# A change to a kernel

A Trainium2 kernel in Tile. Each change is traced through the code before it is run; then its result is given, and at the end why.

## The inputs

From the reference program:

~~~python
D_MODEL = 1024
BATCH = 1
SEQ = 512
DEPTH = 1
SSD_INNER = D_MODEL
SSD_HEAD_DIM = 64
SSD_HEADS = SSD_INNER // SSD_HEAD_DIM
SSD_GROUPS = 4
SSD_STATE = 128
SSD_CHUNK = 128
SSD_CONV = 4
SSD_BC = SSD_GROUPS * SSD_STATE
SSD_CONV_CH = SSD_INNER + 2 * SSD_BC
DT_MIN = 0.001
DT_MAX = 0.1
ATT_HEAD_DIM = 64
ATT_HEADS = D_MODEL // 128
ATT_INNER = ATT_HEADS * ATT_HEAD_DIM
Q_BLOCK = 128
N_GROUPS = 4
EXPERTS_PER_GROUP = 4
N_EXPERTS = N_GROUPS * EXPERTS_PER_GROUP
TOP_K = 2
EXPERT_FF = D_MODEL // 2
IN_SIZES = (SSD_INNER, SSD_CONV_CH, SSD_HEADS, ATT_INNER, ATT_INNER, ATT_INNER, ATT_HEADS, D_MODEL, D_MODEL)
N_IN = sum(IN_SIZES)
N_MOD = 6
DEEPNORM_ALPHA = (2 * DEPTH) ** 0.25
DEEPNORM_BETA = (8 * DEPTH) ** -0.25
LN_EPS = 1e-5
kernel_name = 'hybrid_ssd_fox_hmoe_deepnorm_adaln'
~~~

The reference program's inputs, by name, type and shape:

~~~text
x: float32 [1, 512, 1024]
c: float32 [1, 1024]
w_mod: float32 [1, 1024, 6144]
b_mod: float32 [1, 6144]
w_in: float32 [1, 1024, 6680]
conv_w: float32 [1, 4, 2048]
conv_b: float32 [1, 2048]
dt_bias: float32 [1, 16]
a_log: float32 [1, 16]
d_skip: float32 [1, 16]
ssd_norm_w: float32 [1, 1024]
forget_b: float32 [1, 8]
w_ssd_o: float32 [1, 1024, 1024]
w_att_o: float32 [1, 512, 1024]
w_o: float32 [1, 1024, 1024]
ln1_g: float32 [1, 1024]
ln1_b: float32 [1, 1024]
w_router_group: float32 [1, 1024, 4]
b_router_group: float32 [1, 4]
w_router_expert: float32 [1, 1024, 16]
b_router_expert: float32 [1, 16]
w_gate: float32 [1, 16, 1024, 512]
w_up: float32 [1, 16, 1024, 512]
w_down: float32 [1, 16, 512, 1024]
ln2_g: float32 [1, 1024]
ln2_b: float32 [1, 1024]
~~~

## The kernel

This version passes the check below. Parts that the changes do not touch are left out, as marked.

~~~python
from contextlib import ExitStack, contextmanager
import concourse.bass as bass
import concourse.tile as tile
from concourse import mybir
from concourse.bass import ds
from concourse.masks import make_identity
from concourse._compat import with_exitstack
F32 = mybir.dt.float32
F32R = mybir.dt.float32r
BF16 = mybir.dt.bfloat16
I32 = mybir.dt.int32
AF = mybir.ActivationFunctionType
ALU = mybir.AluOpType
AX = mybir.AxisListType
P = 128
S = 512
D = 1024
NT = S // P
KT = D // P
FF = 512
NE = 16
ALPHA = 2.0 ** 0.25
EPS = 1e-5
NEG = -1.0e30
BIG = 32768.0
UNIT = 512
EVAC = 400
LA, SA = 1, 2
W3 = 4
XS = 3
S0, S1 = 5, 6
AHEAD = [6] * 13
class Chunk:
    def __init__(self, mem, tl, u0, n):
        self.mem, self.tl, self.u0, self.n = mem, tl, u0, n
        self.ap = mem.tiles[tl][:, u0 * UNIT:(u0 + n) * UNIT]
    def v(self, *dims):
        n = 1
        for d in dims:
            n *= d
        a = self.ap[:, :n]
        if len(dims) == 1:
            return a
        if len(dims) == 2:
            return a.rearrange("p (a b) -> p a b", b=dims[1])
        return a.rearrange("p (a b c) -> p a b c", b=dims[1], c=dims[2])
    def free(self):
        self.mem.free(self)
class Mem:
    def __init__(self, pool, name, n_units, dtype, per_tile=4):
        self.tiles, self.state, self.clock, self.name, self.kept, self.packed = [], [], 0, name, 0, False
        while n_units > 0:
            n = min(per_tile, n_units)
            self.tiles.append(pool.tile([P, n * UNIT], dtype, name=f"{name}{len(self.tiles)}"))
            self.state.append([0] * n)
            n_units -= n
    def room(self, n, reserve=0):
        if sum(x is not None for st in self.state for x in st) < n + reserve:
            return False
        return any(None not in st[u:u + n] for st in self.state for u in range(0, len(st) - n + 1, n))
    def alloc(self, n):
        best = None
        for t, st in enumerate(self.state):
            for u in range(0, len(st) - n + 1, n):
                run = st[u:u + n]
                if None in run:
                    continue
                key = (n < 4 and t < self.kept, self.packed and None not in st, max(run), t, u)
                if best is None or key < best:
                    best = key
        if best is None:
            raise RuntimeError(f"{self.name}: no room for {n} units: {self.state}")
        t, u = best[-2:]
        for i in range(u, u + n):
            self.state[t][i] = None
        return Chunk(self, t, u, n)
    def free(self, ch):
        self.clock += 1
        for i in range(ch.u0, ch.u0 + ch.n):
            assert self.state[ch.tl][i] is None
            self.state[ch.tl][i] = self.clock
class Banks:
    def __init__(self, tiles):
        self.tiles, self.i = tiles, 0
    def get(self):
        self.i += 1
        return self.tiles[(self.i - 1) % len(self.tiles)]
@with_exitstack
def hybrid_layer(ctx: ExitStack, tc: tile.TileContext, A, out, dump=None):
    nc = tc.nc
    def dbg(name, ap):
        if dump is not None and name in dump:
            nc.sync.dma_start(dump[name], ap)
    cp = ctx.enter_context(tc.tile_pool(name="cp", bufs=1))
    psp = ctx.enter_context(tc.tile_pool(name="psp", bufs=1, space=bass.MemoryType.PSUM))
    banks = [psp.tile([P, 512], F32, name=f"bank{i}") for i in range(8)]
    mm = Banks(banks[0:3])
    tr = Banks(banks[3:5])
    sc = Banks(banks[5:8])
    FM = Mem(cp, "fm", 46, F32)
    RM = Mem(cp, "rm", 48, F32R)
    FM.kept = 4
# ... lines 103 to 106 left out
    def row_bcast(src, n, off=0):
        return bass.AP(tensor=src.tensor, offset=src.offset + off, ap=[[0, P], [1, n]])
    xts = []
    for i in range(NT):
        c_ = FM.alloc(2)
        nc.sync.dma_start(c_.v(D), x2[i * P:(i + 1) * P, :])
        xts.append(c_)
    rwc = FM.alloc(1)
    rw = rwc.ap[0:112, 0:P]
# ... lines 116 to 120 left out
    ident = cp.tile([P, P], F32, name="ident")
    make_identity(nc, ident)
    itf = cp.tile([P, P], F32, name="itf")
    nc.gpsimd.iota(itf, pattern=[[1, P]], base=0, channel_multiplier=0, allow_small_or_imprecise_dtypes=True)
    pcol = cp.tile([P, 1], F32, name="pcol")
    nc.gpsimd.iota(pcol, pattern=[[1, 1]], base=0, channel_multiplier=1, allow_small_or_imprecise_dtypes=True)
    tri = cp.tile([P, P], F32, name="tri")
    nc.vector.tensor_scalar(tri, itf, pcol, None, op0=ALU.is_ge)
    negm = cp.tile([P, P], F32, name="negm")
    nc.vector.tensor_scalar(negm, itf, pcol, NEG, op0=ALU.is_gt, op1=ALU.mult)
    ones = cp.tile([P, P], F32, name="ones")
    nc.vector.memset(ones, 1.0)
    epsc = cp.tile([P, 1], F32, name="epsc")
    nc.vector.memset(epsc, EPS)
    bias24 = cp.tile([P, 24], F32, name="bias24")
    nc.sync.dma_start(bias24[:, 0:16], row_bcast(A["dt_bias"], 16))
    nc.sync.dma_start(bias24[:, 16:24], row_bcast(A["forget_b"], 8))
    nega = cp.tile([P, 16], F32, name="nega")
    nc.sync.dma_start(nega, row_bcast(A["a_log"], 16))
    dsk = cp.tile([P, 8], F32, name="dsk")
# ... lines 141 to 148 left out
    nc.sync.dma_start(wdf[:, :, 16:24], w_in_k[:, :, 4624:4632])
    colp = tr.get()
    nc.tensor.transpose(colp[:, 0:112], rw, ident[0:112, 0:112])
    cols = cp.tile([P, 112], F32, name="cols")
# ... lines 153 to 155 left out
    ctan = cp.tile([P, KT], F32, name="ctan")
    nc.scalar.activation(ctan, cols[:, 0:8], AF.Tanh, scale=0.5)
    cact = cp.tile([P, KT], F32, name="cact")
    nc.vector.scalar_tensor_tensor(cact, ctan, 1.0, cols[:, 0:8], op0=ALU.add, op1=ALU.mult)
    nc.vector.tensor_scalar(cact, cact, 0.5, None, op0=ALU.mult)
    def ln_stats(src, name):
        st = cp.tile([P, 2, 6], F32, name=f"st_{name}")
        mv = cp.tile([P, 4], F32, name=f"mv_{name}")
        for hf in range(2):
            nc.vector.bn_stats(st[:, hf, :], src[:, hf * 512:(hf + 1) * 512])
        nc.vector.bn_aggr(mv[:, 0:2], st)
        nc.scalar.activation(mv[:, 2:3], mv[:, 1:2], AF.Sqrt, bias=epsc)
        nc.vector.reciprocal(mv[:, 2:3], mv[:, 2:3])
        return mv
# ... lines 170 to 174 left out
    def split(hi, lo, src):
        nc.scalar.copy(hi, src)
        nc.vector.tensor_tensor(lo, src, hi.bitcast(F32), op=ALU.subtract)
    class Stream:
        def __init__(self):
            self.raws, self.parts, self.raw_of = [], [], {}
            self.nload = self.nsplit = self.ntake = 0
            self.load_ahead, self.split_ahead = 3, 2
        def add(self, units, loads, parts):
            for n, part in enumerate(parts):
                self.parts.append((len(self.raws), n == len(parts) - 1) + part)
            self.raws.append((units, loads))
        def load(self, upto, must):
            while self.nload < len(self.raws) and self.nload <= upto:
                units, loads = self.raws[self.nload]
                if self.nload > must and not FM.room(units):
                    return
                raw = FM.alloc(units)
                loads(raw)
                self.raw_of[self.nload] = raw
                self.nload += 1
        def pump(self):
            pos = self.ntake
            while True:
                if self.nsplit < len(self.parts):
                    at = self.parts[self.nsplit][0]
                    self.load(at + self.load_ahead, at if self.nsplit <= pos else -1)
                if self.nsplit >= len(self.parts) or self.nsplit > pos + self.split_ahead:
                    return
                r, last, units, view, shape = self.parts[self.nsplit]
                if r >= self.nload or (self.nsplit > pos and not RM.room(2 * units)):
                    return
                hi = RM.alloc(units)
                if self.nsplit > pos and not RM.room(units):
                    hi.free()
                    return
                lo = RM.alloc(units)
                hv, lv = hi.v(*shape), lo.v(*shape)
                split(hv, lv, view(self.raw_of[r]))
                if last:
                    self.raw_of.pop(r).free()
                self.parts[self.nsplit] = (r, hi, lo, hv, lv)
                self.nsplit += 1
        def take(self):
            self.pump()
            self.ntake += 1
            r = self.parts[self.ntake - 1][1:]
            self.parts[self.ntake - 1] = (self.parts[self.ntake - 1][0],)
            return r
    ws = Stream()
    def add_cols(w, offs, k_tiles=KT):
        wk = w.rearrange("(k p) n -> p k n", p=P)
        n = len(offs)
        def loads(raw):
            r = raw.v(k_tiles, n * P)
            j = 0
            while j < n:
                m = 1
                while j + m < n and offs[j + m] == offs[j] + m * P:
                    m += 1
                nc.sync.dma_start(r[:, :, j * P:(j + m) * P], wk[:, :, offs[j]:offs[j] + m * P])
                j += m
        def view(j):
            return lambda raw: raw.v(k_tiles, n * P)[:, :, j * P:(j + 1) * P]
        u = k_tiles * P // UNIT
        ws.add(u * n, loads, [(u, view(j), (k_tiles, P)) for j in range(n)])
    def rows_of(w, k0, nk):
        return w.rearrange("(k p) n -> p k n", p=P)[:, k0:k0 + nk, :]
    def add_rows(w, k0, nk, n):
        def loads(raw):
            nc.sync.dma_start(raw.v(nk, n), rows_of(w, k0, nk))
        def view(t):
            return lambda raw: raw.v(2, D)[:, t, :]
        ws.add(4, loads, [(2, view(t), (D,)) for t in range(2)])
# ... lines 249 to 262 left out
    for k0 in range(0, KT, 2):
        add_rows(A["w_o"][0], k0, 2, D)
    wg_all, wu_all, wd_all = A["w_gate"][0], A["w_up"][0], A["w_down"][0]
    class Experts:
        def __init__(self, experts, raws, parts):
            self.src = []
            for wg_, wu_, wd_ in experts:
                for w in (wg_, wu_):
                    self.src += [(rows_of(w, k0, 4), 4, FF) for k0 in (0, 4)]
                self.src += [(rows_of(wd_, k0, 2), 2, D) for k0 in (0, 2)]
            self.raws, self.parts = raws, parts
            self.state = (0, 0, 0, 0)
        @property
        def state(self):
            return self.nload, self.nsplit, self.ntake, self.ndrop
        @state.setter
        def state(self, st):
            self.nload, self.nsplit, self.ntake, self.ndrop = st
        def load(self):
            while self.nload < len(self.src) and self.nload - self.nsplit // 2 < len(self.raws):
                src, nk, n = self.src[self.nload]
                nc.sync.dma_start(self.raws[self.nload % len(self.raws)].v(nk, n), src)
                self.nload += 1
        def pump(self, ahead):
            self.load()
            while self.nsplit < min(self.ntake + ahead, 2 * len(self.src), self.ndrop + len(self.parts),
                                    2 * self.nload):
                n = self.nsplit
                hi, lo = self.parts[n % len(self.parts)]
                split(hi, lo, self.raws[n // 2 % len(self.raws)].v(2, D)[:, n % 2, :])
                self.nsplit += 1
                self.load()
        def take(self, ahead):
            self.pump(1 + ahead)
            self.ntake += 1
            assert self.nsplit >= self.ntake, (self.state, len(self.raws), len(self.parts))
            return self.parts[(self.ntake - 1) % len(self.parts)]
        def drop(self):
            self.ndrop += 1
    ew = Experts([(wg_all[e], wu_all[e], wd_all[e]) for e in range(NE)], [], [])
    w_mod_k = w_mod.rearrange("(k p) n -> p k n", p=P)
    modc = cp.tile([P, 16], F32, name="modc")
    def mod_chunk(c0s, accs):
        raws = []
        for c0 in c0s:
            raws.append(FM.alloc(4))
            nc.sync.dma_start(raws[-1].v(KT, 256), w_mod_k[:, :, c0:c0 + 256])
        for k in range(KT):
            for raw, acc in zip(raws, accs):
                r = raw.v(KT, 256)[:, k, :]
                if k == 0:
                    nc.vector.tensor_scalar(acc, r, cact[:, 0:1], None, op0=ALU.mult)
                else:
                    nc.vector.scalar_tensor_tensor(acc, r, cact[:, k:k + 1], acc, op0=ALU.mult, op1=ALU.add)
        for raw in raws:
            raw.free()
    def mm3(pt, whi, wlo, act, nk, ks=None):
        for k in ks if ks is not None else range(nk):
            ah, al = act[k]
            nc.tensor.matmul(pt, whi[:, k, :], ah.ap, start=(k == 0), stop=False)
            nc.tensor.matmul(pt, whi[:, k, :], al.ap, start=False, stop=False)
            nc.tensor.matmul(pt, wlo[:, k, :], ah.ap, start=False, stop=(k == nk - 1))
    acc6 = banks[0:3] + banks[5:8]
    hT = []
    for j in range(4):
        accs = [FM.alloc(1), FM.alloc(1)]
        mod_chunk([D + j * 256, j * 256], [a.v(256) for a in accs])
        for sc_, acc in zip((1, 0), accs):
            pt = tr.get()
            for t in range(2):
                nc.tensor.matmul(pt[:, t:t + 1], acc.v(256)[:, t * P:(t + 1) * P], ones[:, 0:1], start=True, stop=True)
            o = 8 * sc_ + 2 * j
            nc.vector.scalar_tensor_tensor(modc[:, o:o + 2], pt[:, 0:2], float(sc_), cols[:, 8 + o:10 + o],
                                           op0=ALU.add, op1=ALU.add)
            acc.free()
        ws.load(j, -1)
        for k in (2 * j, 2 * j + 1):
            pt = tr.get()
            for i in range(NT):
                nc.tensor.transpose(pt[:, i * P:(i + 1) * P], xts[i].v(D)[:, k * P:(k + 1) * P], ident)
            hi, lo, full = RM.alloc(1), RM.alloc(1), FM.alloc(1)
            nc.scalar.activation(hi.ap, pt, AF.Identity, bias=modc[:, k:k + 1], scale=modc[:, 8 + k:9 + k])
            nc.scalar.activation(full.ap, pt, AF.Identity, bias=modc[:, k:k + 1], scale=modc[:, 8 + k:9 + k])
            nc.vector.tensor_tensor(lo.ap, full.ap, hi.ap.bitcast(F32), op=ALU.subtract)
            dbg(f"hT{k}", full.ap)
            full.free()
            hT.append((hi, lo))
        if j == 0:
            ws.load_ahead, ws.split_ahead = 0, 1
# ... lines 352 to 357 left out
    for c_ in xts:
        c_.free()
    def proj(act, nk):
        hi, lo, hv, lv = ws.take()
        pt = mm.get()
        mm3(pt, hv, lv, act, nk)
        hi.free()
        lo.free()
        return pt
    hp = ExitStack()
    hp.enter_context(tc.high_priority(100000))
    wdr = cp.tile([P, KT, 48], F32R, name="wdr")
# ... lines 370 to 372 left out
    i2 = cp.tile([48, 24], F32, name="i2")
# ... lines 374 to 386 left out
    for nm in ("pre", "npre", "u", "s", "s2", "pl", "sp", "a24", "tot", "dtoe"):
        sm[nm] = cp.tile([P, NT, 24], F32, name=f"sm_{nm}")
# ... lines 389 to 413 left out
    r64 = cp.tile([P, NT, 64], F32, name="r64")
    nc.vector.memset(r64, 0.0)
    nc.vector.tensor_copy(r64[:, :, 0:24], cs)
    fo = cp.tile([P, 8], F32, name="fo")
# ... lines 418 to 437 left out
    self32 = cp.tile([64, 32], F32, name="self32")
    nc.vector.tensor_tensor(self32, ident[0:64, 0:32], ident[0:64, 32:64], op=ALU.add)
    selT = cp.tile([64, 24], F32R, name="selT")
# ... lines 441 to 465 left out
    for hi, lo, _, _ in first:
        hi.free()
        lo.free()
    def proj_in():
        return ready.pop(0) if ready else proj(hT, KT)
    for g in range(4):
# ... lines 472 to 534 left out
        for t in range(2):
            j = 2 * g + t
            Ms = []
            for hh in range(2):
# ... lines 539 to 541 left out
                M = FM.alloc(1)
# ... lines 543 to 550 left out
            E = FM.alloc(1)
# ... lines 552 to 590 left out
    for j in range(8):
        nc.vector.scalar_tensor_tensor(gun[j].ap, gun[j].ap, cols[:, 104 + j:105 + j], ssq.ap,
                                       op0=ALU.mult, op1=ALU.mult)
        hi, lo = RM.alloc(1), RM.alloc(1)
        nc.scalar.copy(hi.ap, gun[j].ap)
        nc.vector.tensor_tensor(lo.ap, gun[j].ap, hi.ap.bitcast(F32), op=ALU.subtract)
        dbg(f"g{j}", gun[j].ap)
        gun[j].free()
        gT.append((hi, lo))
    ssq.free()
    oF = []
    for j in range(4):
# ... lines 603 to 605 left out
        nc.scalar.copy(vv.ap, proj(hT, KT))
        pt = tr.get()
        for c in range(NT):
            nc.tensor.transpose(pt[:, c * P:(c + 1) * P], vv.ap[:, c * P:(c + 1) * P], ident)
# ... lines 610 to 613 left out
        mxs = cp.tile([P, 2, NT, 2], F32, name=f"mxs{j}")
        for hh in range(2):
            h = 2 * j + hh
            hs = slice(hh * 64, (hh + 1) * 64)
            pf = sc.get()
            nc.tensor.matmul(pf, selT[:, 16 + h:17 + h].to_broadcast([64, P]), rowsR, start=True, stop=True)
            nf, nfm = FM.alloc(1), FM.alloc(1)
            nc.scalar.mul(nf.ap, pf, -1.0)
            nc.vector.tensor_tensor(nfm.v(NT, P), nf.v(NT, P), negm[:, None, :].to_broadcast([P, NT, P]), op=ALU.add)
            for i in range(NT):
                w = (i + 1) * P
                ps = sc.get()
                if ps is po:
                    ps = sc.get()
                nc.tensor.matmul(ps[:, 0:w], q.ap[hs, i * P:(i + 1) * P], kk.ap[hs, 0:w], start=True, stop=True)
                L = FM.alloc(1)
                fq = fcs[:, i, h:h + 1]
# ... lines 631 to 636 left out
                sm_ = mxs[:, hh, i, 1:2]
                nc.vector.tensor_reduce(mx, L.ap[:, 0:w], axis=AX.X, op=ALU.max, negate=True)
                nc.scalar.activation(L.ap[:, 0:w], L.ap[:, 0:w], AF.Exp, bias=mx, accum_out=sm_)
                nc.vector.reciprocal(sm_, sm_)
                nc.vector.tensor_scalar(L.ap[:, 0:w], L.ap[:, 0:w], sm_, None, op0=ALU.mult)
                pp = tr.get()
                for c in range(i + 1):
                    nc.tensor.transpose(pp[:, c * P:(c + 1) * P], L.ap[:, c * P:(c + 1) * P], ident)
                L.free()
                PT = FM.alloc(1)
# ... lines 647 to 657 left out
        nc.scalar.copy(o.ap, po)
        dbg(f"o{j}", o.ap)
        oF.append(o)
        for t in (q, kk, vt):
            t.free()
    rowsC.free()
    wr = cp.tile([P, KT, 20], F32, name="wr")
    nc.sync.dma_start(wr[:, :, 0:4], A["w_router_group"][0].rearrange("(k p) n -> p k n", p=P))
    nc.sync.dma_start(wr[:, :, 4:20], A["w_router_expert"][0].rearrange("(k p) n -> p k n", p=P))
    br = cp.tile([P, 20], F32, name="br")
# ... lines 668 to 670 left out
    def mod_row(idx, plus, row, col=None):
        def piece(j):
# ... lines 673 to 675 left out
            bt = cp.tile([1, 256], F32, name=f"bt{idx}_{j}", tag="bt", bufs=2)
            nc.sync.dma_start(bt, b_mod[0:1, idx * D + j * 256:idx * D + (j + 1) * 256])
            nc.vector.tensor_tensor(a[0:1], a[0:1], bt, op=ALU.add)
            pt = tr.get()
            nc.tensor.matmul(pt[:, 0:256], ones, a, start=True, stop=True)
            if col is not None:
                for t in range(2):
                    nc.tensor.matmul(pt[:, 256 + t:257 + t], a[:, t * P:(t + 1) * P], ones[:, 0:1],
                                     start=True, stop=True)
                nc.vector.tensor_scalar(col[:, 2 * j:2 * j + 2], pt[:, 256:258], plus, None, op0=ALU.add)
            nc.vector.tensor_scalar(row[:, j * 256:(j + 1) * 256], pt[:, 0:256], plus, None, op0=ALU.add)
            acc.free()
        todo.extend((lambda j=j: piece(j)) for j in range(4))
    gt1c, gt2c, sc2c, sh2c = (FM.alloc(2) for _ in range(4))
    gt1, gt2, sc2, sh2 = (c_.v(D) for c_ in (gt1c, gt2c, sc2c, sh2c))
    col2 = cp.tile([P, 2, KT], F32, name="col2")
    mod_row(2, 1.0, gt1)
# ... lines 693 to 695 left out
    def some():
        if todo:
            todo.pop(0)()
    ys = []
    for j in range(8):
        pt = proj(gT, KT)
        y = FM.alloc(1)
        nc.scalar.mul(y.ap, pt, 0.5)
        ys.append(y)
        some()
    for hi, lo in gT:
# ... lines 707 to 709 left out
    for j in range(4):
        hi, lo = RM.alloc(1), RM.alloc(1)
        nc.scalar.copy(hi.ap, oF[j].ap)
        nc.vector.tensor_tensor(lo.ap, oF[j].ap, hi.ap.bitcast(F32), op=ALU.subtract)
        oF[j].free()
        oT.append((hi, lo))
    ya = []
    for j in range(8):
        pt = proj(oT, 4)
        y = FM.alloc(1)
        nc.scalar.mul(y.ap, pt, 0.5)
        ya.append(y)
        some()
    for hi, lo in oT:
        hi.free()
        lo.free()
    mg = []
    for j in range(8):
        for y in (ys[j], ya[j]):
# ... lines 729 to 733 left out
        nc.vector.tensor_tensor(ys[j].ap, ys[j].ap, ya[j].ap, op=ALU.add)
        hi, lo = RM.alloc(1), RM.alloc(1)
        nc.scalar.copy(hi.ap, ys[j].ap)
        nc.vector.tensor_tensor(lo.ap, ys[j].ap, hi.ap.bitcast(F32), op=ALU.subtract)
        dbg(f"m{j}", ys[j].ap)
        ys[j].free()
        ya[j].free()
        mg.append((hi, lo))
    for hi, lo in hT:
        hi.free()
        lo.free()
    rtc = [FM.alloc(4), 0]
    def rtile(nm, shape, dt=F32):
        if dt is not F32:
            return cp.tile(shape, dt, name=f"rt_{nm}")
        n = 1
        for d in shape[1:]:
            n *= d
        a = rtc[0].ap[:, rtc[1]:rtc[1] + n]
        rtc[1] += -(-n // 2) * 2
        assert rtc[1] <= 4 * UNIT
        for ax_ in range(len(shape) - 1, 1, -1):
            a = a.rearrange("p (a b) -> p a b", b=shape[ax_]) if ax_ == len(shape) - 1 else \
                a.rearrange("p (a b) c -> p a b c", b=shape[ax_])
        return a
# ... lines 759 to 772 left out
    nc.vector.memset(bigb[:, 0:1], BIG / P)
    while todo:
        some()
    ln1c = FM.alloc(4)
    ln1g, ln1b = (ln1c.v(2, D)[:, t, :] for t in range(2))
    nc.sync.dma_start(ln1g, row_bcast(A["ln1_g"], D))
    nc.sync.dma_start(ln1b, row_bcast(A["ln1_b"], D))
    wo = [ws.take() for _ in range(KT)]
    xrc = [FM.alloc(4) for _ in range(2)]
    xrs = [c_.v(2, D)[:, t, :] for c_ in xrc for t in range(2)]
    for i in range(NT):
        nc.sync.dma_start(xrs[i], x2[i * P:(i + 1) * P, :])
    for _ in range(W3):
        ew.raws.append(FM.alloc(4))
    ew.load()
    lg = rtile("lg", [P, NT, 20])
    gm, m1c, m2c, tmx = (rtile(n, [P, NT]) for n in ("gm", "m1c", "m2c", "tmx"))
    tg, pen = rtile("tg", [P, NT, 4]), rtile("pen", [P, NT, 4])
    t16, em, oh1, oh2, rk = (rtile(n, [P, NT, 16]) for n in ("t16", "em", "oh1", "oh2", "rk"))
    selb = rtile("selb", [P, NT, 16], BF16)
    mm2 = Banks([banks[0], banks[1], banks[2], banks[5]])
    blg, brk = banks[6], banks[7]
    def first_max(mx, src, t, tm, dst=None):
        nc.vector.tensor_reduce(mx, src, axis=AX.X, op=ALU.max)
        nc.vector.scalar_tensor_tensor(t, src, mx, rev[:, 0:t.shape[-1]], op0=ALU.is_equal, op1=ALU.mult)
        nc.vector.tensor_reduce(tm, t, axis=AX.X, op=ALU.max)
        if dst is not None:
            nc.vector.tensor_scalar(dst, t, tm, None, op0=ALU.is_equal)
    def route(i):
        nc.vector.tensor_tensor(lg[:, i, :], blg[:, i * 20:(i + 1) * 20], br, op=ALU.add)
        tm = tmx[:, i:i + 1]
        first_max(gm[:, i:i + 1], lg[:, i, 0:4], tg[:, i, :], tm)
        nc.vector.tensor_scalar(pen[:, i, :], tg[:, i, :], tm, NEG, op0=ALU.not_equal, op1=ALU.mult)
        nc.vector.tensor_tensor(em[:, i, :].rearrange("p (g e) -> p g e", e=4),
                                lg[:, i, 4:20].rearrange("p (g e) -> p g e", e=4),
                                pen[:, i, :].unsqueeze(2).to_broadcast([P, 4, 4]), op=ALU.add)
        first_max(m1c[:, i:i + 1], em[:, i, :], t16[:, i, :], tm, oh1[:, i, :])
        nc.vector.scalar_tensor_tensor(em[:, i, :], oh1[:, i, :], 2.0 * NEG, em[:, i, :], op0=ALU.mult, op1=ALU.add)
        first_max(m2c[:, i:i + 1], em[:, i, :], t16[:, i, :], tm)
        nc.vector.scalar_tensor_tensor(selb[:, i, :], t16[:, i, :], tm, oh1[:, i, :], op0=ALU.is_equal, op1=ALU.add)
    def ranks(i):
        pr = brk[:, i * 16:(i + 1) * 16]
        for c in range(i):
            nc.tensor.matmul(pr, onesb, selb[:, c, :], start=(c == 0), stop=False)
        nc.tensor.matmul(pr, trisb, selb[:, i, :], start=(i == 0), stop=True)
        return nc.vector.scalar_tensor_tensor(rk[:, i, :], pr, 1.0, selb[:, i, :], op0=ALU.add, op1=ALU.mult)
    @contextmanager
    def in_order(engines):
        traced = nc.cur_bb.bb.instructions
        n, prev = len(traced), {}
        yield
        for ins in traced[n:]:
            if ins.engine in engines:
                if ins.engine in prev:
                    tc.add_manual_dep(ins, prev[ins.engine], mybir.DependencyInfo(
                        mybir.DependencyClass.NoSync, mybir.DependencyReason.DATA), reason="in_order")
                prev[ins.engine] = ins.name
    h2s, h2Ts, wps = [None] * NT, [None] * NT, [None] * NT
    def w_o(i):
        wps[i] = [mm2.get(), mm2.get()]
        tsl = slice(i * P, (i + 1) * P)
        for halves in ((0,), (1,)) if i == NT - 1 else ((0, 1),):
            for k in range(KT):
                mh, ml = mg[k]
                wh, wl = wo[k][0:2]
                for sta, mov in ((mh, wh), (mh, wl), (ml, wh)):
                    for hf in halves:
                        nc.tensor.matmul(wps[i][hf], sta.ap[:, tsl], mov.ap[:, hf * 512:(hf + 1) * 512],
                                         start=(k == 0 and sta is mh and mov is wh),
                                         stop=(k == KT - 1 and sta is ml))
    def norms(i):
        r, mv = xrs[i], cp.tile([P, 8], F32, name=f"mv_{i}")
        h2s[i], h2Ts[i] = FM.alloc(2), FM.alloc(2)
        h2, junk = h2s[i].v(D), h2Ts[i].v(D)
        for hf in range(2):
            hs = slice(hf * 512, (hf + 1) * 512)
            nc.vector.tensor_tensor(h2[:, hs], wps[i][hf], gt1[:, hs], op=ALU.mult)
        nc.vector.scalar_tensor_tensor(r, r, ALPHA, h2, op0=ALU.mult, op1=ALU.add, accum_out=mv[:, 0:1])
        for n, (dst, gain, bias, acc) in enumerate(((r, ln1g, ln1b, mv[:, 4:5]), (h2, sc2, sh2, None))):
            m_, v_ = mv[:, 4 * n + 1:4 * n + 2], mv[:, 4 * n + 2:4 * n + 3]
            nc.vector.tensor_scalar(m_, mv[:, 4 * n:4 * n + 1], -1.0 / D, None, op0=ALU.mult)
            nc.scalar.activation(junk, r, AF.Square, bias=m_, accum_out=v_)
            nc.scalar.activation(v_, v_, AF.Sqrt, bias=epsc, scale=1.0 / D)
            if dst is r:
                nc.vector.scalar_tensor_tensor(h2, r, m_, gain, op0=ALU.add, op1=ALU.mult)
            else:
                nc.vector.scalar_tensor_tensor(h2, r, m_, gain, op0=ALU.add, op1=ALU.mult)
            nc.vector.reciprocal(v_, v_)
            if acc is not None:
                nc.vector.scalar_tensor_tensor(dst, h2, v_, bias, op0=ALU.mult, op1=ALU.add, accum_out=acc)
            else:
                nc.vector.scalar_tensor_tensor(dst, h2, v_, bias, op0=ALU.mult, op1=ALU.add)
        nc.sync.dma_start(h2d[i * P:(i + 1) * P, :], h2)
    def logits(i):
        h2T, h2 = h2Ts[i].v(D), h2s[i].v(D)
        for hf in range(2):
            pt = tr.get()
            for k in range(4):
                nc.tensor.transpose(pt[:, k * P:(k + 1) * P], h2[:, (4 * hf + k) * P:(4 * hf + k + 1) * P], ident)
            nc.scalar.copy(h2T[:, hf * 512:(hf + 1) * 512], pt)
        h2s[i].free()
        for k in range(KT):
            nc.tensor.matmul(blg[:, i * 20:(i + 1) * 20], h2T[:, k * P:(k + 1) * P], wr[:, k, :],
                             start=(k == 0), stop=(k == KT - 1))
        h2Ts[i].free()
        keep_x1(i)
    def keep_x1(i):
        r = xrs[i]
        nc.scalar.mul(r, r, ALPHA)
        nc.sync.dma_start(moed[i * P:(i + 1) * P, :], r)
    def last(i, between):
        r = xrs[i]
        h2a, h2b = h2s[i] = FM.alloc(2), FM.alloc(2)
        h2Ts[i] = FM.alloc(2)
        t, h2, h2T = h2a.v(D), h2b.v(D), h2Ts[i].v(D)
        halves = [slice(hf * 512, (hf + 1) * 512) for hf in range(2)]
        st = cp.tile([P, 2, 6], F32, name="st_l")
        mv = cp.tile([P, 4], F32, name="mv_l")
        def stat():
            nc.vector.bn_aggr(mv[:, 0:2], st)
            nc.scalar.activation(mv[:, 2:3], mv[:, 1:2], AF.Sqrt, bias=epsc)
            nc.vector.reciprocal(mv[:, 2:3], mv[:, 2:3])
        for hf, hs in enumerate(halves):
            nc.vector.tensor_tensor(t[:, hs], wps[i][hf], gt1[:, hs], op=ALU.mult)
            nc.vector.scalar_tensor_tensor(r[:, hs], r[:, hs], ALPHA, t[:, hs], op0=ALU.mult, op1=ALU.add)
            nc.vector.bn_stats(st[:, hf, :], r[:, hs])
        stat()
        for hf, hs in enumerate(halves):
            nc.vector.scalar_tensor_tensor(r[:, hs], r[:, hs], mv[:, 0:1], ln1g[:, hs], op0=ALU.subtract, op1=ALU.mult)
            nc.vector.scalar_tensor_tensor(r[:, hs], r[:, hs], mv[:, 2:3], ln1b[:, hs], op0=ALU.mult, op1=ALU.add)
            nc.vector.bn_stats(st[:, hf, :], r[:, hs])
        stat()
        nc.vector.scalar_tensor_tensor(mv[:, 3:4], mv[:, 0:1], -1.0, mv[:, 2:3], op0=ALU.mult, op1=ALU.mult)
        for hf, hs in enumerate(halves):
            nc.scalar.activation(t[:, hs], r[:, hs], AF.Identity, bias=mv[:, 3:4], scale=mv[:, 2:3])
        for hf, hs in enumerate(halves):
            nc.vector.tensor_tensor(h2[:, hs], t[:, hs], sc2[:, hs], op=ALU.mult)
            nc.vector.tensor_tensor(h2[:, hs], h2[:, hs], sh2[:, hs], op=ALU.add)
        nc.sync.dma_start(h2d[i * P:(i + 1) * P, :], h2)
        for hf in range(2):
            pt = tr.get()
            for k in range(4 * hf, 4 * hf + 4):
                nc.tensor.transpose(pt[:, k % 4 * P:(k % 4 + 1) * P], t[:, k * P:(k + 1) * P], ident)
            for k in range(4 * hf, 4 * hf + 4):
                nc.scalar.activation(h2T[:, k * P:(k + 1) * P], pt[:, k % 4 * P:(k % 4 + 1) * P], AF.Identity,
                                     bias=col2[:, 1, k:k + 1], scale=col2[:, 0, k:k + 1])
        between()
        for k in range(KT):
            nc.tensor.matmul(blg[:, i * 20:(i + 1) * 20], h2T[:, k * P:(k + 1) * P], wr[:, k, :],
                             start=(k == 0), stop=(k == KT - 1))
        keep_x1(i)
        for c_ in (h2a, h2b, h2Ts[i]):
            c_.free()
    ET = mybir.EngineType
    def between():
        route(2)
        for i in range(3):
            ranks(i)
    with in_order((ET.PE, ET.DVE, ET.Activation)):
        w_o(0)
        w_o(1)
        norms(0)
        logits(0)
        norms(1)
        w_o(2)
        route(0)
        logits(1)
        ew.raws.append(xrc[0])
        ew.load()
        norms(2)
        w_o(3)
        route(1)
        logits(2)
        last(3, between)
        ew.raws.append(ln1c)
        ew.raws.append(xrc[1])
        ew.load()
        route(3)
        ranks(3)
    for hi, lo in mg:
        hi.free()
        lo.free()
    for t in wo:
        t[0].free()
        t[1].free()
    for c_ in (gt1c, sc2c, sh2c):
        c_.free()
    dbg("lg", lg)
    bg, bua, bub, by0, by1 = banks[0], banks[1], banks[2], banks[5], banks[6]
    tr = Banks([banks[3], banks[4]])
    bix = banks[7]
    RM.packed = True
    xTb = [(RM.alloc(2), RM.alloc(2)) for _ in range(2)]
    hTb = [(RM.alloc(1), RM.alloc(1)) for _ in range(2)]
    while RM.room(4):
        c_ = RM.alloc(4)
        ew.parts.append((c_.ap[:, 0:D], c_.ap[:, D:2 * D]))
    FM.packed = True
    xgb = [FM.alloc(2) for _ in range(2)]
    for c_ in xgb:
        nc.gpsimd.memset(c_.v(D), 0.0)
    yob = [FM.alloc(2) for _ in range(3)]
    sgs = [FM.alloc(1) for _ in range(2)]
    while FM.room(4):
        ew.raws.append(FM.alloc(4))
    ohb = rtile("ohb", [P, 2, NT, P], BF16)
    ohx = rtile("ohx", [P, NT, P], BF16)
    rkx = rtile("rkx", [P, NT])
    ixs = [rtile(f"ix{t}", [P, 1], I32) for t in range(5)]
    gws = [rtile(f"gw{t}", [P, 1]) for t in range(5)]
    def onehots(oh, ranks):
        for c in range(NT):
            nc.vector.tensor_scalar(oh[:, c, :], itb, ranks[:, c:c + 1], None, op0=ALU.is_equal)
    def tokens(t, oh, xg, au, n0=0, n1=5):
        pi = bix[:, 64 + n0:64 + n1]
        nc.tensor.matmul(pi, onesb, bigb[:, n0:n1], start=True, stop=False)
        for c in range(NT):
            nc.tensor.matmul(pi, oh[:, c, :], au(c)[:, n0:n1], start=False, stop=(c == NT - 1))
        if n0 == 0:
            nc.vector.tensor_scalar(ixs[t], bix[:, 64:65], bix[:, 65:66], None, op0=ALU.add)
            nc.gpsimd.indirect_dma_start(out=xg.v(D), out_offset=None, in_=h2d[:, :],
                                         in_offset=bass.IndirectOffsetOnAxis(ap=ixs[t][:, 0:1], axis=0),
                                         bounds_check=S - 1, oob_is_err=False)
        if n1 == 5:
            nc.vector.tensor_reduce(gws[t], bix[:, 66:69], axis=AX.X, op=ALU.add)
    def base_tokens(e, n0=0, n1=5):
        tokens(e % 4, ohb[:, e % 2], xgb[e % 2], lambda c: aux[:, c, e, :], n0, n1)
    def x_split(xg, dst):
        hi, lo = dst
        for hf in range(2):
            pt = tr.get()
            for k in range(4):
                nc.tensor.transpose(pt[:, k * P:(k + 1) * P], xg.v(D)[:, (4 * hf + k) * P:(4 * hf + k + 1) * P], ident)
            sl = slice(hf * 512, (hf + 1) * 512)
            nc.scalar.copy(hi.v(D)[:, sl], pt)
            nc.vector.tensor_tensor(lo.v(D)[:, sl], pt, hi.v(D)[:, sl].bitcast(F32), op=ALU.subtract)
    def gates_of_all():
        ge = rtile("ge", [P, NT, 4])
        nc.vector.tensor_tensor(ge, lg[:, :, 0:4], gm.unsqueeze(2).to_broadcast([P, NT, 4]), op=ALU.subtract)
        nc.scalar.activation(ge, ge, AF.Exp)
        gp, ew, p1, p2 = (rtile(n, [P, NT]) for n in ("gp", "ew", "p1", "p2"))
        nc.vector.tensor_tensor(ew, m2c, m1c, op=ALU.subtract)
        nc.scalar.activation(ew, ew, AF.Exp)
        nc.vector.tensor_tensor(oh2, selb, oh1, op=ALU.subtract)
        nc.vector.tensor_reduce(gp, ge, axis=AX.X, op=ALU.add)
        nc.vector.scalar_tensor_tensor(p1, ew, 1.0, gp, op0=ALU.add, op1=ALU.mult)
        nc.vector.reciprocal(p1, p1)
        nc.vector.tensor_tensor(p2, p1, ew, op=ALU.mult)
        nc.vector.tensor_tensor(oh1, oh1, p1.unsqueeze(2).to_broadcast([P, NT, 16]), op=ALU.mult)
        nc.vector.tensor_tensor(oh2, oh2, p2.unsqueeze(2).to_broadcast([P, NT, 16]), op=ALU.mult)
        gates = rtile("gates", [P, NT, 16])
        nc.vector.tensor_tensor(gates, oh1, oh2, op=ALU.add)
        dbg("gates", gates)
        for t in range(3):
            nc.vector.tensor_copy(aux[:, :, :, 2 + t], gates)
            if t < 2:
                nc.vector.tensor_tensor(gates, gates, aux[:, :, :, 2 + t], op=ALU.subtract)
        base_tokens(0, 2, 5)
    MAXO = 4
    cnt = rtile("cnt", [P, 16])
    cnti = rtile("cnti", [P, 17], I32)
    ext = rtile("ext", [P, 2, 16])
    nov = rtile("nov", [P, 1])
    def counts():
        pc = bix[:, 72:88]
        for c in range(NT):
            nc.tensor.matmul(pc, onesb, selb[:, c, :], start=(c == 0), stop=(c == NT - 1))
        nc.vector.tensor_copy(cnt, pc)
        nc.vector.tensor_copy(cnti[:, 0:16], cnt)
        for b in range(2):
            nc.vector.tensor_scalar(ext[:, b, :], cnt, float((b + 2) * P) + 0.5, None, op0=ALU.is_gt)
        nc.vector.tensor_reduce(nov, ext, axis=AX.XY, op=ALU.add)
        nc.vector.tensor_copy(cnti[:, 16:17], nov)
        dbg("cnt", cnt)
    with in_order((ET.DVE, ET.Activation)):
        onehots(ohb[:, 0], rk[:, :, 0])
        base_tokens(0, 0, 2)
        counts()
        onehots(ohb[:, 1], rk[:, :, 1])
        gates_of_all()
        ew.pump(S0)
        x_split(xgb[0], xTb[0])
        ew.pump(S1)
        base_tokens(1)
        onehots(ohb[:, 0], rk[:, :, 2])
    class Ffn:
        def __init__(self, xT, hT_, sg, yo, ys_):
            self.xh, self.xl = xT[0].v(KT, P), xT[1].v(KT, P)
            self.hh, self.hl = hT_
            self.sg, self.yo, self.ys = sg, yo, ys_
        def pair(self, outs, k, wh, wl, first, last, sh, sl):
            for n, (sta, mov) in enumerate(((sh, wh), (sh, wl), (sl, wh))):
                for pt, cs_ in outs:
                    nc.tensor.matmul(pt, sta[:, k, :], mov[:, cs_], start=(first and n == 0), stop=(last and n == 2))
        def up(self, bank, kp, part, cs_):
            hv, lv = (p_.rearrange("p (a b) -> p a b", b=FF) for p_ in part)
            for t in range(2):
                k = 2 * kp + t
                self.pair([(bank, cs_)], k, hv[:, t, :], lv[:, t, :], k == 0, k == 7, self.xh, self.xl)
        def silu(self, bank):
            nc.scalar.activation(self.sg.ap, bank, AF.Silu)
        def hid(self, pu, pt):
            sg = self.sg
            for half in range(2):
                cs_ = slice(half * 256, half * 256 + 256)
                ins = nc.vector.tensor_tensor(sg.ap[:, cs_], sg.ap[:, cs_], pu[:, cs_], op=ALU.mult)
                for t in (2 * half, 2 * half + 1):
                    nc.tensor.transpose(pt[:, t * P:(t + 1) * P], sg.ap[:, t * P:(t + 1) * P], ident)
                nc.scalar.copy(self.hh.ap[:, cs_], pt[:, cs_])
                nc.vector.tensor_tensor(self.hl.ap[:, cs_], pt[:, cs_], self.hh.ap[:, cs_].bitcast(F32),
                                        op=ALU.subtract)
            return ins
        def down(self, kf, part):
            self.pair([(self.ys[0], slice(0, 512)), (self.ys[1], slice(512, 1024))], kf, part[0], part[1],
                      kf == 0, kf == 3, self.hh.v(4, P), self.hl.v(4, P))
        def add(self, t):
            yo = self.yo
            for hf, b in enumerate(self.ys):
                hs = slice(hf * 512, (hf + 1) * 512)
                nc.vector.scalar_tensor_tensor(yo.v(D)[:, hs], b, gws[t], gt2[:, hs], op0=ALU.mult, op1=ALU.mult)
            nc.gpsimd.indirect_dma_start(out=moed[:, :], out_offset=bass.IndirectOffsetOnAxis(ap=ixs[t][:, 0:1], axis=0),
                                         in_=yo.v(D), in_offset=None, bounds_check=S - 1, oob_is_err=False,
                                         compute_op=ALU.add)
    def expert(e, strm, more=False, before=None):
        o = 1 - e % 2
        f = Ffn(xTb[e % 2], hTb[e % 2], sgs[e % 2], yob[e % 2], (by0, by1))
        fx = Ffn(xTb[o], hTb[o], sgs[o], yob[2], (bg, bua))
        if strm is ew and e + 2 < NE:
            base_tokens(e + 2)
        if more:
            nc.vector.tensor_scalar(rkx, rk[:, :, e], float(P), None, op0=ALU.subtract)
            onehots(ohx, rkx)
            tokens(4, ohx, yob[2], lambda c: aux[:, c, e, :])
        if before is not None:
            before()
        kept = []
        def part(n, run):
            p_ = strm.take(AHEAD[n])
            run(p_)
            if more and n < 8:
                kept.append(p_)
            else:
                strm.drop()
        for kp in range(4):
            part(kp, lambda p_: f.up(bg, kp, p_, slice(0, 512)))
        f.silu(bg)
        for kp in range(4):
            part(4 + kp, lambda p_: f.up(bua, kp, p_, slice(0, 512)))
            if more and kp == XS:
                x_split(yob[2], xTb[o])
        ins = f.hid(bua, bub)
        with tc.issue_after(ins.ins):
            if more:
                for kp in range(8):
                    fx.up((by0, by1)[kp // 4], kp % 4, kept[kp], slice(0, 512))
                    strm.drop()
                    strm.pump(AHEAD[8])
                    if kp == 3:
                        fx.silu(by0)
                fx.hid(by1, bub)
            if strm is ew and e + 1 < NE:
                x_split(xgb[o], xTb[o])
                if e + 3 < NE:
                    onehots(ohb[:, o], rk[:, :, e + 3])
            def downs(kf, p_):
                f.down(kf, p_)
                if more:
                    fx.down(kf, p_)
            for kf in range(4):
                part(8 + kf, lambda p_: downs(kf, p_))
            if more:
                fx.add(4)
            strm.pump(AHEAD[12])
        return f
    n_toks = [nc.values_load(cnti[0:1, e:e + 1], min_val=0, max_val=S) for e in range(NE)]
    finish = None
    for e in range(NE):
        at = ew.state, tr.i
        with tc.If(n_toks[e] <= P) as cmp:
            f = expert(e, ew, before=finish)
        after = ew.state
        ew.state, tr.i = at
        with cmp.Else():
            expert(e, ew, True, finish)
        assert after == ew.state
        finish = lambda f=f, e=e: f.add(e % 4)
    r_ = [c_.v(2, D) for c_ in ew.raws[-3:]]
    ln2g, ln2b, ms, junk = r_[0][:, 0, :], r_[0][:, 1, :], [q_[:, t, :] for q_ in r_[1:] for t in range(2)], yob[0].v(D)
    nc.sync.dma_start(ln2g, row_bcast(A["ln2_g"], D))
    nc.sync.dma_start(ln2b, row_bcast(A["ln2_b"], D))
# ... lines 1163 to 1189 left out
    def over(t):
# ... lines 1191 to 1193 left out
        strm = Experts([[w[ds(e_reg, 1)].rearrange("e k n -> (e k) n") for w in (wg_all, wu_all, wd_all)]],
                       ew.raws[:-3], ew.parts)
        strm.pump(AHEAD[12])
        nc.vector.tensor_tensor(rkt, rk, ohe[:, t:t + 1, :].to_broadcast([P, NT, 16]), op=ALU.mult)
        nc.vector.tensor_reduce(rkx, rkt, axis=AX.X, op=ALU.add)
        nc.vector.tensor_scalar(rkx, rkx, ob[:, t:t + 1], None, op0=ALU.subtract)
# ... lines 1200 to 1203 left out
        nc.vector.tensor_copy(auxc, auxf)
        onehots(ohx, rkx)
        tokens(t % 2, ohx, xgb[t % 2], lambda c: auxc[:, c, :])
        x_split(xgb[t % 2], xTb[t % 2])
        expert(t, strm).add(t % 2)
    with ExitStack() as nest:
        for t in range(MAXO):
            nest.enter_context(tc.If(n_over > t))
# ... lines 1212 to 1214 left out
    for i in range(NT):
        m = ms[i]
        if i % 2:
            mv = cp.tile([P, 4], F32, name=f"mv_c{i}")
# ... lines 1219 to 1231 left out
_INS = ['x', 'c', 'w_mod', 'b_mod', 'w_in', 'conv_w', 'conv_b', 'dt_bias', 'a_log', 'd_skip', 'ssd_norm_w',
        'forget_b', 'w_ssd_o', 'w_att_o', 'w_o', 'ln1_g', 'ln1_b', 'w_router_group', 'b_router_group',
        'w_router_expert', 'b_router_expert', 'w_gate', 'w_up', 'w_down', 'ln2_g', 'ln2_b']
def kernel(**inputs):
# ... lines 1236 to 1242 left out
    for name in _INS:
        a = _np.ascontiguousarray(inputs[name])
        arrays[f"in_{name}"] = a
        args[name] = nc.dram_tensor(f"in_{name}", a.shape, _mybir.dt.from_np(a.dtype), kind="ExternalInput").ap()
    out = nc.dram_tensor("out_0", (1, S, D), F32, kind="ExternalOutput").ap()
    with _tile.TileContext(nc) as tc:
        hybrid_layer(tc, args, out)
    r = _run(nc, [arrays], core_ids=[0])
    return r.results[0]["out_0"]
~~~

## The check

Each version is built for the chip and then run in the instruction-level simulator with its race detector on. The run must end, and the outputs must be finite and agree with the reference within bounds. A version can fail by a data race, a semaphore race, a deadlock, NaN or inf, wrong values, a read of memory that it has not written, or a refusal by the build. The simulator fills memory that was never written with NaN and refuses most reads of bytes that still belong to an earlier tile. Tile gives a tile its slot at its first write; tiles of one tag take their slots in the order in which the code first writes them, while other ready work may be reordered; a deadlock over slots is found when the kernel is built. The race detector takes semaphore waits and drains, with what follows from them, as order. Queue order serves between TensorE's matmuls and transposes, except in the row-tile case below; on another engine it does not order a compute instruction's write after an earlier compute instruction's read, whatever the distance. It also counts as data races, when nothing orders them, two engines on one PSUM bank and 32-partition quadrant, reads included; two matmuls from different row tiles of one tiling mode into one bank and quadrant; and two Pool instructions in which different Q7 cores both read or both write the same 16 partitions, the cores being counted from each operand's start partition. A wait on an engine's compute instruction covers its earlier compute instructions. Most reads of SBUF or PSUM bytes last written under another tensor's name are refused, padding included.

## Change 1, to the kernel above

~~~diff
--- before.py
+++ after.py
@@ -28,7 +28,7 @@
 LA, SA = 1, 2
 W3 = 4
 XS = 3
-S0, S1 = 5, 6
+S0, S1, S2 = 2, 4, 6
 AHEAD = [6] * 13
 class Chunk:
     def __init__(self, mem, tl, u0, n):
@@ -916,65 +916,41 @@
             for k in range(4 * hf, 4 * hf + 4):
                 nc.scalar.activation(h2T[:, k * P:(k + 1) * P], pt[:, k % 4 * P:(k % 4 + 1) * P], AF.Identity,
                                      bias=col2[:, 1, k:k + 1], scale=col2[:, 0, k:k + 1])
-        between()
         for k in range(KT):
             nc.tensor.matmul(blg[:, i * 20:(i + 1) * 20], h2T[:, k * P:(k + 1) * P], wr[:, k, :],
                              start=(k == 0), stop=(k == KT - 1))
+        between()
         keep_x1(i)
         for c_ in (h2a, h2b, h2Ts[i]):
             c_.free()
     ET = mybir.EngineType
-    def between():
-        route(2)
-        for i in range(3):
-            ranks(i)
-    with in_order((ET.PE, ET.DVE, ET.Activation)):
-        w_o(0)
-        w_o(1)
-        norms(0)
-        logits(0)
-        norms(1)
-        w_o(2)
-        route(0)
-        logits(1)
-        ew.raws.append(xrc[0])
-        ew.load()
-        norms(2)
-        w_o(3)
-        route(1)
-        logits(2)
-        last(3, between)
+    bg, bua, bub, by0, by1 = banks[0], banks[1], banks[2], banks[5], banks[6]
+    bix = banks[7]
+    xTb, hTb, xgb, yob, sgs = [], [], [], [], []
+    def setup_experts():
+        for hi, lo in mg:
+            hi.free()
+            lo.free()
+        for t in wo:
+            t[0].free()
+            t[1].free()
+        for c_ in (gt1c, sc2c, sh2c):
+            c_.free()
+        RM.packed = FM.packed = True
+        for _ in range(2):
+            xTb.append((RM.alloc(2), RM.alloc(2)))
+            hTb.append((RM.alloc(1), RM.alloc(1)))
+        while RM.room(4):
+            c_ = RM.alloc(4)
+            ew.parts.append((c_.ap[:, 0:D], c_.ap[:, D:2 * D]))
+        xgb.extend(FM.alloc(2) for _ in range(2))
+        for c_ in xgb:
+            nc.gpsimd.memset(c_.v(D), 0.0)
+        yob.extend(FM.alloc(2) for _ in range(3))
+        sgs.extend(FM.alloc(1) for _ in range(2))
         ew.raws.append(ln1c)
         ew.raws.append(xrc[1])
         ew.load()
-        route(3)
-        ranks(3)
-    for hi, lo in mg:
-        hi.free()
-        lo.free()
-    for t in wo:
-        t[0].free()
-        t[1].free()
-    for c_ in (gt1c, sc2c, sh2c):
-        c_.free()
-    dbg("lg", lg)
-    bg, bua, bub, by0, by1 = banks[0], banks[1], banks[2], banks[5], banks[6]
-    tr = Banks([banks[3], banks[4]])
-    bix = banks[7]
-    RM.packed = True
-    xTb = [(RM.alloc(2), RM.alloc(2)) for _ in range(2)]
-    hTb = [(RM.alloc(1), RM.alloc(1)) for _ in range(2)]
-    while RM.room(4):
-        c_ = RM.alloc(4)
-        ew.parts.append((c_.ap[:, 0:D], c_.ap[:, D:2 * D]))
-    FM.packed = True
-    xgb = [FM.alloc(2) for _ in range(2)]
-    for c_ in xgb:
-        nc.gpsimd.memset(c_.v(D), 0.0)
-    yob = [FM.alloc(2) for _ in range(3)]
-    sgs = [FM.alloc(1) for _ in range(2)]
-    while FM.room(4):
-        ew.raws.append(FM.alloc(4))
     ohb = rtile("ohb", [P, 2, NT, P], BF16)
     ohx = rtile("ohx", [P, NT, P], BF16)
     rkx = rtile("rkx", [P, NT])
@@ -1027,7 +1003,6 @@
             nc.vector.tensor_copy(aux[:, :, :, 2 + t], gates)
             if t < 2:
                 nc.vector.tensor_tensor(gates, gates, aux[:, :, :, 2 + t], op=ALU.subtract)
-        base_tokens(0, 2, 5)
     MAXO = 4
     cnt = rtile("cnt", [P, 16])
     cnti = rtile("cnti", [P, 17], I32)
@@ -1044,17 +1019,44 @@
         nc.vector.tensor_reduce(nov, ext, axis=AX.XY, op=ALU.add)
         nc.vector.tensor_copy(cnti[:, 16:17], nov)
         dbg("cnt", cnt)
-    with in_order((ET.DVE, ET.Activation)):
+    def start_experts():
         onehots(ohb[:, 0], rk[:, :, 0])
         base_tokens(0, 0, 2)
         counts()
         onehots(ohb[:, 1], rk[:, :, 1])
+        ew.pump(S1)
+        x_split(xgb[0], xTb[0])
+        ew.pump(S2)
+        base_tokens(1, 0, 2)
         gates_of_all()
+        for e in range(2):
+            base_tokens(e, 2, 5)
+        onehots(ohb[:, 0], rk[:, :, 2])
+    def between():
+        route(2)
+        for i in range(3):
+            ranks(i)
+    with in_order((ET.PE, ET.DVE, ET.Activation)):
+        w_o(0)
+        w_o(1)
+        norms(0)
+        logits(0)
+        norms(1)
+        w_o(2)
+        route(0)
+        logits(1)
+        ew.raws.append(xrc[0])
+        ew.load()
+        norms(2)
+        w_o(3)
+        route(1)
+        logits(2)
+        last(3, between)
+        setup_experts()
         ew.pump(S0)
-        x_split(xgb[0], xTb[0])
-        ew.pump(S1)
-        base_tokens(1)
-        onehots(ohb[:, 0], rk[:, :, 2])
+        route(3)
+        ranks(3)
+        start_experts()
     class Ffn:
         def __init__(self, xT, hT_, sg, yo, ys_):
             self.xh, self.xl = xT[0].v(KT, P), xT[1].v(KT, P)
~~~

### Trace

1. The hunks in order.
 - Constants: `S0, S1 = 5, 6` becomes `S0, S1, S2 = 2, 4, 6`, the pump depths.
 - `last`: `between()` moves behind the eight matmuls into `blg[:, 60:80]` (bank 6).
 - The first `in_order` block moves down. The frees of `mg`, `wo`, `gt1c`, `sc2c`, `sh2c` and the allocation of `xTb`, `hTb`, `ew.parts`, `xgb`, `yob`, `sgs` go into `setup_experts`. `xTb` and `hTb` now alternate, and the two late `ew.raws.append` calls and the load follow. `tr = Banks([banks[3], banks[4]])`, `dbg("lg", lg)` and `while FM.room(4)` are gone.
 - `gates_of_all` loses `base_tokens(0, 2, 5)`.
 - `start_experts` holds the former second block, with expert 1's tokens split into columns 0:2 and 2:5. Everything runs under one `in_order` over PE, DVE and Activation; the former second block covered only DVE and Activation.

2. Does `between()` read anything disturbed by the matmuls now before it? `route(2)` reads `blg[:, 40:60]`; the group for i=3 writes columns 60:80 with `start=True` at k=0. The Trainium skill's PSUM page says first_mm clears has_written bits over the bank and leaves data in unwritten bytes. Group 2 was complete, so its sums stay. The DVE read of bank 6 now falls after the PE writes in program order, and Tile serializes two engines on one bank. `ranks(0..2)` read `selb[:, 0..2]`, written by `route(0)`, `route(1)` and `route(2)`, all traced earlier. Closed.

3. Are chunks freed while still to be used? `setup_experts()` is traced after `last(3, between)`. The last readers of `mg` and `wo` are the matmuls of `w_o(3)`; of `gt1`, `sc2`, `sh2`, the DVE lines of `last`. `route(3)` reads `blg`, `br`, `rev` and `rtile` views inside `rtc[0]`, which is not freed. A freed chunk is only a Python region of a permanent tile such as `fm3`, so later writers get their WAR waits through Tile's access history. The loads into `ln1c` and `xrc[1]` come after the DVE reads of `ln1b` and after `keep_x1(3)`'s DMA out of `xrs[3]`, which Tile also orders.

4. RM packing with alternating allocations. All 12 tiles of 4 units are free once `mg` and `wo` are released, as far as the printed lines show. `xTb[0]` takes 2+2 in tile A. `hTb[0]` takes 1+1 in tile B. The high half of `xTb[1]` prefers partly filled B (packed key False); the low half takes C 0:2; `hTb[1]` takes C 2 and C 3. Three tiles are used and nine are left, so nine parts. The former order, two tiles of `xTb` and one of `hTb`, also gave nine. No loss.

5. FM: does dropping `while FM.room(4)` shorten `ew.raws`? Of 46 units, held are `rtc` 4, four first raws 16, `xrc` 8, `ln1c` 4 and `gt2c` 2: 34. `xgb` 4, `yob` 6 and `sgs` 2 take 12, total 46. On the visible holdings the removed loop had nothing to append, and the allocations themselves occur in the same order after the same frees, `FM.packed` being True in both versions before the first of them. `ew.raws` is therefore 4 + `xrc[0]` + `ln1c` + `xrc[1]` = 7. `ew.raws[-3:]` and `ew.raws[:-3]` keep 3 and 4 entries.

6. Can growth of `ew.raws` remap a loaded buffer? `load` uses `self.nload % len(self.raws)`, the split uses `n // 2 % len(self.raws)`. Loads 0..3 occur at length 4, load 4 at length 5, loads 5 and 6 at length 7, all with `nsplit` 0 and index below the length. The first `ew.pump(S0)` is after the last append. Indices therefore agree. pump(2) splits parts 0 and 1 from raw 0, after which `load` refills raw 0 with source 7, ordered behind the splits' reads. pump(4) splits 2 and 3, pump(6) splits 4 and 5. The limit `ndrop + 9` is not reached. Expert 0's first `take(6)` pumps towards 7. Each later take finds `nsplit >= ntake`. With `more`, eight kept parts still leave one slot of nine for a ninth part, while drops occur before part 8 is taken.

7. Names before first use. `bix`, `xgb`, `xTb` and the rest are bound before the calls. `ohb`, `rkx`, `ixs`, `gws` and `cnt` are made by statements that precede the moved `with`. The local `ew` in `gates_of_all` shadows only inside that function; `start_experts` uses the outer one. `tr` is still `Banks(banks[3:5])`, the same two tiles, only with a running counter; `at = ew.state, tr.i` saves and restores that counter. `rtile` calls keep their order, so the 2048-column assert sees the same sum.

8. Bank 7 is both `brk` (columns 0:64) and `bix`. The trace order is `ranks(0..2)`, `ranks(3)`, tokens of expert 0 in 64:66, counts in 72:88, tokens of expert 1 in 64:66, then 66:69 for expert 0 and 66:69 for expert 1. Does a later `start=True` spoil an open group? Each group ends with its `stop` before the next begins, and TensorE is kept in program order by `in_order`. Its clear affects bits, and each result is read by DVE (`rk`, `ixs[t]`, `cnt`, `gws[t]`). Rewriting 64:66 for expert 1 while `ixs[0]` is being computed would be a PE/DVE conflict, but that is the same bank of one tile and Tile orders it.

9. The split tokens. `base_tokens(1, 0, 2)` reads `aux[:, c, 1, 0:2]` before gates exist; `gates_of_all` writes only `aux[:, :, :, 2 + t]`, so columns 0 and 1 must come from earlier code, as `base_tokens(0, 0, 2)` already required (the setup of `aux` is left out). Afterwards the loop `for e in range(2): base_tokens(e, 2, 5)` needs both one-hots: `ohb[:, 0]` still holds expert 0 and `ohb[:, 1]` expert 1, because `onehots(ohb[:, 0], rk[:, :, 2])` comes after the loop. With `n0 == 2` no gather is issued; with `n1 == 5` `gws[0]` and `gws[1]` are written. Expert 0 then calls `base_tokens(2)` with `ohb[:, 0]`, which holds expert 2. No stale mask.

10. The gather and x_split. `xgb` is zeroed on gpsimd before the gather in trace order, so out-of-bound rows are 0. `x_split(xgb[0], xTb[0])` follows the gather and reads all 1024 columns. Every added operand repeats an existing form: gpsimd still touches SBUF only, and the PSUM reads remain on DVE and ACT.

11. Could PE in `in_order` close a cycle? The edges run from each instruction to its predecessor in trace order, and data edges run the same way: gather after `ixs`, transposes after gather, splits after transposes. New DMA or Pool work carries no `in_order` edge. No tag with rotating slots is first written in the merged block. A graph whose edges all point backwards in trace order has no cycle.

12. Weighing. The riskiest new access is the late `base_tokens(e, 2, 5)` reading `ohb` and `aux`; it is closed by the refill `onehots(ohb[:, 0], rk[:, :, 2])` standing after the loop. Next is `ew.pump(S0)` writing RM units that `w_o(3)` just read, covered by Tile's access history. No fault followed from any step; the remaining doubt lies in the left-out holdings of FM and in the setup of `aux`. The forecast is that the version passes.

Verdict before the run: it passes the check (chance of passing: 88 in 100).

### Result

The version passed the check.

## Why change 1 passed

A near version read memory that it had not written, or went out of bounds:

~~~text
RuntimeError: Attempt to read data for sbuf tensor rt_aux_3518 (id: 94) accessed memory that's partially uninitialized
~~~

From that version to this one:

~~~diff
--- before.py
+++ after.py
@@ -1028,7 +1028,8 @@
         x_split(xgb[0], xTb[0])
         ew.pump(S2)
-        base_tokens(1)
+        base_tokens(1, 0, 2)
         gates_of_all()
-        base_tokens(0, 2, 5)
+        for e in range(2):
+            base_tokens(e, 2, 5)
         onehots(ohb[:, 0], rk[:, :, 2])
     def between():
~~~

The risk is reading the gate columns of `aux` before they exist. `gates_of_all` is the only printed writer of columns 2 to 4, through `aux[:, :, :, 2 + t]` for t = 0, 1, 2. In `tokens` the matmul operand is `au(c)[:, n0:n1]`, so the column range alone decides whether those bytes are read.

In `start_experts`, `base_tokens(1, 0, 2)` stands before `gates_of_all()` and takes only columns 0 and 1. The call with 2, 5 runs for experts 0 and 1 afterwards, while `ohb[:, 0]` and `ohb[:, 1]` still hold their one-hots; `onehots(ohb[:, 0], rk[:, :, 2])` comes last.

The near version had `base_tokens(1)` in that early place, with the default 0 to 5. Its message names `rt_aux_3518` as "partially uninitialized", which fits columns 0 and 1 filled and 2 to 4 not. The message names no instruction; the reader is likely the matmul over `aux[:, c, 1, 0:5]`. Before the change `base_tokens(1)` followed `gates_of_all()`, which protected it.

The deciding rule, no read of bytes never written, comes from the check; the order of write and read comes from the code.

On a chip. No chip run of this version is shown, and a pass in the simulator leaves that open.

The trace in hindsight. The forecast was right. Step 9 decided it: it set the reads of `aux` columns 0:2 before `gates_of_all`, the reads of 2:5 after it, and the refill of `ohb[:, 0]` behind both. The counts hold: 34 + 12 = 46 units in FM, nine parts, seven raws. Step 9 left the writer of `aux` columns 0 and 1 open and step 5 the unseen holdings of FM, since those lines are left out; the pass shows that neither causes a failure in the simulator.

To carry over. When a call that reads a column range of a shared table is moved ahead of the code that fills some columns, compare the call's default range with the columns written by then, and check that any later call for the remaining columns still finds its mask in place.
